# Per-head output RMS norm: squares split into float32r high and low parts and summed on the tensor engine against a float32r copy of the ones matrix

A Trainium2 kernel in raw Bass, reviewed for correctness before it was run.

## The reference

~~~python
import math
import jax
import jax.numpy as jnp
from jax import lax
import numpy as np
D_MODEL = 1024
BATCH = 1
SEQ = 512
DEPTH = 1
DEC_BATCH = 1
DEC_SEQ = 32
PAST_LEN = 256
CHUNK = 64
REC_BLOCK = CHUNK // 4
HG_HEADS = 4
HG_DK = 128
HG_DV = 128
GDN_HEADS = 4
GDN_DK = 128
GDN_DV = 128
CONV_W = 4
D_FF = -(-(8 * D_MODEL) // (3 * 256)) * 256
N_MOD = 6
EPS = 1e-6
HG_QK = HG_HEADS * HG_DK
HG_V = HG_HEADS * HG_DV
GDN_QK = GDN_HEADS * GDN_DK
GDN_V = GDN_HEADS * GDN_DV
CONV_CH = 2 * GDN_QK + GDN_V
IN_SIZES = (HG_QK, HG_QK, HG_V, HG_V, GDN_QK, GDN_QK, GDN_V, GDN_HEADS, GDN_HEADS, GDN_V, D_MODEL, D_MODEL)
D_IN = 2 * HG_QK + 2 * HG_V + 2 * GDN_QK + 2 * GDN_V + 2 * GDN_HEADS + 2 * D_MODEL
kernel_name = "hybrid_hgrn2_gdn_streaming_step"
def rmsnorm(x, w):
    xf = x.astype(jnp.float32)
    y = xf * lax.rsqrt(jnp.mean(jnp.square(xf), axis=-1, keepdims=True) + EPS)
    return (y * w.astype(jnp.float32)).astype(x.dtype)
def l2norm(x):
    xf = x.astype(jnp.float32)
    return xf * lax.rsqrt(jnp.sum(jnp.square(xf), axis=-1, keepdims=True) + EPS)
def split_cols(a, sizes):
    out, start = [], 0
    for s in sizes:
        out.append(a[..., start:start + s])
        start += s
    return out
def to_blocks(a, n_blocks):
    B, T = a.shape[:2]
    pad = [(0, 0), (0, n_blocks * REC_BLOCK - T)] + [(0, 0)] * (a.ndim - 2)
    a = jnp.pad(a, pad).reshape((B, n_blocks, REC_BLOCK) + a.shape[2:])
    return jnp.moveaxis(a, (1, 3), (0, 2))
def from_blocks(o, T):
    n, B, H, L, d = o.shape
    return o.transpose(1, 0, 3, 2, 4).reshape(B, n * L, H, d)[:, :T]
def chunk_gla(q, k, v, log_f, s0):
    T = q.shape[1]
    n = -(-T // REC_BLOCK)
    incl = jnp.tril(jnp.ones((REC_BLOCK, REC_BLOCK), dtype=bool))
    blocks = tuple(to_blocks(a.astype(jnp.float32), n) for a in (q, k, v, log_f))
    def step(S, blk):
        qc, kc, vc, gc = blk
        G = jnp.cumsum(gc, axis=2)
        rel = jnp.exp(jnp.where(incl[:, :, None], G[:, :, :, None, :] - G[:, :, None, :, :], -jnp.inf))
        A = jnp.einsum("bhtd,bhsd,bhtsd->bhts", qc, kc, rel)
        o = jnp.einsum("bhtd,bhdv->bhtv", qc * jnp.exp(G), S) + jnp.einsum("bhts,bhsv->bhtv", A, vc)
        G_last = G[:, :, -1:, :]
        S = jnp.exp(G_last[:, :, 0, :, None]) * S + jnp.einsum("bhsd,bhsv->bhdv", kc * jnp.exp(G_last - G), vc)
        return S, o
    S, o = lax.scan(step, s0.astype(jnp.float32), blocks)
    return from_blocks(o, T), S
def chunk_gated_delta(q, k, v, log_a, beta, s0):
    T = q.shape[1]
    n = -(-T // REC_BLOCK)
    dv = v.shape[-1]
    incl = jnp.tril(jnp.ones((REC_BLOCK, REC_BLOCK), dtype=bool))
    strict = jnp.tril(jnp.ones((REC_BLOCK, REC_BLOCK), dtype=bool), -1)
    eye = jnp.eye(REC_BLOCK, dtype=jnp.float32)
    blocks = tuple(to_blocks(a.astype(jnp.float32), n) for a in (q, k, v, log_a, beta))
    def step(S, blk):
        qc, kc, vc, gc, bc = blk
        G = jnp.cumsum(gc, axis=-1)
        rel = jnp.exp(jnp.where(incl, G[..., :, None] - G[..., None, :], -jnp.inf))
        M = jnp.where(strict, bc[..., :, None] * rel * jnp.einsum("bhtd,bhsd->bhts", kc, kc), 0.0)
        rhs = jnp.concatenate([bc[..., None] * vc, (bc * jnp.exp(G))[..., None] * kc], axis=-1)
        sol = lax.linalg.triangular_solve(eye + M, rhs, left_side=True, lower=True, unit_diagonal=True)
        u = sol[..., :dv] - jnp.einsum("bhtd,bhdv->bhtv", sol[..., dv:], S)
        qk = jnp.einsum("bhtd,bhsd->bhts", qc, kc) * rel
        o = jnp.einsum("bhtd,bhdv->bhtv", qc * jnp.exp(G)[..., None], S) + jnp.einsum("bhts,bhsv->bhtv", qk, u)
        S = jnp.exp(G[..., -1])[..., None, None] * S + jnp.einsum(
            "bhsd,bhsv->bhdv", kc * jnp.exp(G[..., -1:] - G)[..., None], u)
        return S, o
    S, o = lax.scan(step, s0.astype(jnp.float32), blocks)
    return from_blocks(o, T), S
def causal_conv(u, buf, w):
    T = u.shape[1]
    ext = jnp.concatenate([buf.astype(u.dtype), u], axis=1)
    y = ext[:, 0:T] * w[0]
    for j in range(1, CONV_W):
        y = y + ext[:, j:j + T] * w[j]
    return jax.nn.silu(y), ext[:, -(CONV_W - 1):]
def mixer(h, lb, s_hg, s_gdn, s_conv, w_in, hg_norm, conv_w, a_log, dt_bias, gdn_norm, w_pa, w_pb, w_out):
    B, T, _ = h.shape
    proj = h @ w_in
    hq, hf, hi, hog, gq, gk, gv, ga, gb, gz, gate_a, gate_b = split_cols(proj, IN_SIZES)
    heads = lambda a, d: a.reshape(B, T, -1, d)
    hf = hf.astype(jnp.float32)
    lb = lb.astype(jnp.float32)
    log_f = jnp.logaddexp(jnp.log(lb), jnp.log1p(-lb) + jax.nn.log_sigmoid(hf))
    k_hg = (1.0 - lb) * jax.nn.sigmoid(-hf)
    o_hg, s_hg_new = chunk_gla(heads(hq.astype(jnp.float32), HG_DK) * HG_DK ** -0.5, heads(k_hg, HG_DK),
                               heads(hi, HG_DV), heads(log_f, HG_DK), s_hg)
    o_hg = rmsnorm(o_hg, hg_norm) * jax.nn.silu(heads(hog, HG_DV).astype(jnp.float32))
    conv_out, s_conv_new = causal_conv(jnp.concatenate([gq, gk, gv], axis=-1), s_conv, conv_w)
    cq, ck, cv = split_cols(conv_out, (GDN_QK, GDN_QK, GDN_V))
    q = l2norm(heads(cq, GDN_DK)) * GDN_DK ** -0.5
    k = l2norm(heads(ck, GDN_DK))
    v = heads(cv, GDN_DV)
    log_a = -jnp.exp(a_log.astype(jnp.float32)) * jax.nn.softplus(ga.astype(jnp.float32) + dt_bias.astype(jnp.float32))
    beta = jax.nn.sigmoid(gb.astype(jnp.float32))
    o_gdn, s_gdn_new = chunk_gated_delta(q, k, v, log_a, beta, s_gdn)
    o_gdn = rmsnorm(o_gdn, gdn_norm) * jax.nn.silu(heads(gz, GDN_DV).astype(jnp.float32))
    y_a = o_hg.reshape(B, T, HG_V).astype(h.dtype) @ w_pa
    y_b = o_gdn.reshape(B, T, GDN_V).astype(h.dtype) @ w_pb
    y = jax.nn.sigmoid(gate_a) * y_a + jax.nn.sigmoid(gate_b) * y_b
    return y @ w_out, s_hg_new, s_gdn_new, s_conv_new
def swiglu(h, w_up, w_down):
    gate, up = jnp.split(h @ w_up, 2, axis=-1)
    return (jax.nn.silu(gate) * up) @ w_down
def trunk(x, c, s_hg, s_gdn, s_conv, lbs, w_ada, b_ada, norm_mix, w_in, hg_norm, conv_w, gdn_a_log,
          gdn_dt_bias, gdn_norm, w_proj_a, w_proj_b, w_out, norm_ffn, w_up, w_down, final_norm):
    new_hg, new_gdn, new_conv = [], [], []
    for l in range(DEPTH):
        mod = jax.nn.silu(c) @ w_ada[l] + b_ada[l]
        sh1, sc1, g1, sh2, sc2, g2 = [m[:, None, :] for m in jnp.split(mod, N_MOD, axis=-1)]
        h = rmsnorm(x, norm_mix[l]) * (1.0 + sc1) + sh1
        y, hg, gd, cv = mixer(h, lbs[l], s_hg[l], s_gdn[l], s_conv[l], w_in[l], hg_norm[l], conv_w[l],
                              gdn_a_log[l], gdn_dt_bias[l], gdn_norm[l], w_proj_a[l], w_proj_b[l], w_out[l])
        x = x + g1 * y
        h = rmsnorm(x, norm_ffn[l]) * (1.0 + sc2) + sh2
        x = x + g2 * swiglu(h, w_up[l], w_down[l])
        new_hg.append(hg)
        new_gdn.append(gd)
        new_conv.append(cv)
    return rmsnorm(x, final_norm), jnp.stack(new_hg), jnp.stack(new_gdn), jnp.stack(new_conv)
def setup_inputs(seed: int = 0) -> dict:
    key = jax.random.key(seed)
    ks = jax.random.split(key, 24)
    nrm = lambda k, shape, scale: jax.random.normal(k, shape, jnp.float32) * scale
    dt = jnp.exp(jax.random.uniform(ks[15], (DEPTH, GDN_HEADS), jnp.float32, math.log(1e-3), math.log(1e-1)))
    return {
        "x_prompt": nrm(ks[0], (BATCH, SEQ, D_MODEL), 1.0),
        "x_sample": nrm(ks[1], (DEC_BATCH, DEC_SEQ, D_MODEL), 1.0),
        "state_hgrn": nrm(ks[2], (DEPTH, DEC_BATCH, HG_HEADS, HG_DK, HG_DV), 0.5),
        "state_gdn": nrm(ks[3], (DEPTH, DEC_BATCH, GDN_HEADS, GDN_DK, GDN_DV), 0.1),
        "state_conv": nrm(ks[4], (DEPTH, DEC_BATCH, CONV_W - 1, CONV_CH), 1.0),
        "c_prompt": nrm(ks[5], (BATCH, D_MODEL), 1.0),
        "c_sample": nrm(ks[6], (DEC_BATCH, D_MODEL), 1.0),
        "w_ada": nrm(ks[7], (DEPTH, D_MODEL, N_MOD * D_MODEL), 0.5 * D_MODEL ** -0.5),
        "b_ada": nrm(ks[8], (DEPTH, N_MOD * D_MODEL), 0.02),
        "norm_mix": 1.0 + nrm(ks[9], (DEPTH, D_MODEL), 0.02),
        "w_in": nrm(ks[10], (DEPTH, D_MODEL, D_IN), D_MODEL ** -0.5),
        "hg_lb": nrm(ks[11], (DEPTH, HG_QK), 1.0),
        "hg_norm": 1.0 + nrm(ks[12], (DEPTH, HG_DV), 0.02),
        "conv_w": nrm(ks[13], (DEPTH, CONV_W, CONV_CH), CONV_W ** -0.5),
        "gdn_a_log": jnp.log(jax.random.uniform(ks[14], (DEPTH, GDN_HEADS), jnp.float32, 1.0, 16.0)),
        "gdn_dt_bias": dt + jnp.log(-jnp.expm1(-dt)),
        "gdn_norm": 1.0 + nrm(ks[16], (DEPTH, GDN_DV), 0.02),
        "w_proj_a": nrm(ks[17], (DEPTH, HG_V, D_MODEL), HG_V ** -0.5),
        "w_proj_b": nrm(ks[18], (DEPTH, GDN_V, D_MODEL), GDN_V ** -0.5),
        "w_out": nrm(ks[19], (DEPTH, D_MODEL, D_MODEL), D_MODEL ** -0.5),
        "norm_ffn": 1.0 + nrm(ks[20], (DEPTH, D_MODEL), 0.02),
        "w_up": nrm(ks[21], (DEPTH, D_MODEL, 2 * D_FF), D_MODEL ** -0.5),
        "w_down": nrm(ks[22], (DEPTH, D_FF, D_MODEL), D_FF ** -0.5),
        "final_norm": 1.0 + nrm(ks[23], (D_MODEL,), 0.02),
    }
def reference(x_prompt, x_sample, state_hgrn, state_gdn, state_conv, c_prompt, c_sample, w_ada, b_ada,
              norm_mix, w_in, hg_lb, hg_norm, conv_w, gdn_a_log, gdn_dt_bias, gdn_norm, w_proj_a, w_proj_b,
              w_out, norm_ffn, w_up, w_down, final_norm):
    lbs = jnp.cumsum(jax.nn.softmax(hg_lb.astype(jnp.float32), axis=0), axis=0)
    lbs = lbs - lbs[0:1]
    weights = (w_ada, b_ada, norm_mix, w_in, hg_norm, conv_w, gdn_a_log, gdn_dt_bias, gdn_norm,
               w_proj_a, w_proj_b, w_out, norm_ffn, w_up, w_down, final_norm)
    B = x_prompt.shape[0]
    zero_hg = jnp.zeros((DEPTH, B, HG_HEADS, HG_DK, HG_DV), jnp.float32)
    zero_gdn = jnp.zeros((DEPTH, B, GDN_HEADS, GDN_DK, GDN_DV), jnp.float32)
    zero_conv = jnp.zeros((DEPTH, B, CONV_W - 1, CONV_CH), x_prompt.dtype)
    y_prompt, hg_p, gdn_p, conv_p = trunk(x_prompt, c_prompt, zero_hg, zero_gdn, zero_conv, lbs, *weights)
    y_sample, hg_s, gdn_s, conv_s = trunk(x_sample, c_sample, state_hgrn, state_gdn, state_conv, lbs, *weights)
    return (y_prompt, y_sample, hg_p, gdn_p, conv_p, hg_s, gdn_s, conv_s)
_drawn_inputs = setup_inputs
def setup_inputs(seed=0):
    import zlib
    import numpy as np
    out = dict(_drawn_inputs(seed))
    spreads = {}
    factors = {'state_hgrn': 4.965, 'hg_norm': 8.0, 'gdn_norm': 8.0, 'norm_ffn': 8.0, 'final_norm': 2.903}
    for name, (base, spread) in spreads.items():
        noise = np.random.default_rng([zlib.crc32(name.encode()), seed]).standard_normal(out[name].shape)
        drawn = base * np.exp(spread * noise) if base else spread * noise
        out[name] = jnp.asarray(drawn.astype(out[name].dtype))
    for name, factor in factors.items():
        out[name] = (out[name] * factor).astype(out[name].dtype)
    return out
~~~

## The kernel before

This version passed the check below.

Parts that the change does not touch are left out, as marked.

~~~python
from contextlib import ExitStack
import numpy as np
import concourse.bass as bass
from concourse import mybir
F32 = mybir.dt.float32
F32R = mybir.dt.float32r
U32 = mybir.dt.uint32
ALU = mybir.AluOpType
ACT = mybir.ActivationFunctionType
P = 128
D = 1024
KD = D // P
SEQ, DEC = 512, 32
TOK = SEQ + DEC
HALF = TOK // 2
NH = 4
CONV_W = 4
D_FF = 2816
KF = D_FF // P
QUAD = 32
EPS = 1e-6
RAW = 4
LEVELS = 7
N_CHUNK = SEQ // P
CHUNKS = N_CHUNK + 1
FILLS = [(0, 1), (2, 3), (4,)]
QSCALE = float(P) ** -0.5
EARLY = 4
STAGES = 4
O_ORDER = [4, 5, 6, 7, 0, 1, 2, 3]
COL = dict(hq=0, hf=512, hi=1024, hog=1536, gq=2048, gk=2560, gv=3072, gagb=3584, gz=3592,
           gate_a=4104, gate_b=5128)
EXT = CONV_W - 1 + SEQ + CONV_W - 1 + DEC
CO = EXT - (CONV_W - 1)
SMP = SEQ + CONV_W - 1
VA = dict(b_ada=0, conv_w=48)
VB = dict(norm_mix=0, norm_ffn=8, final=16, hg=24, gdn=25, c=26, conv_state=42)
NA, NB = 96, 78
# ... lines 39 to 44 left out
def make_plan(t):
    jobs, groups, plan = [], [], []
    def tile(w, c0, m=P):
        return w[:, c0:c0 + m].rearrange("(k p) m -> p k m", p=P)
    def add(kind, arg, parts):
# ... lines 50 to 103 left out
    NEED = dict(g_gram=3.0, g_tok=4.0, g_x=0.9, g_y=0.9, g_t=0.2, g_w=1.0, g_u=1.2, g_o=1.6, h_diag=2.2, h_level=2.4, h_k=2.5,
# ... lines 105 to 284 left out
GROUP_USER = dict(ada="dve", gagb="act", conv="act", hi="act", hq="act", hf="act", og="act",
                  gate="act", pa="dve", pb="dve", out="dve", ffg="act", ffu="dve", down="dve")
def build(nc, t, outs):
# ... lines 288 to 319 left out
    with ctx:
        def sb(name, shape, dt=F32):
            return ctx.enter_context(nc.sbuf_tensor(name, shape, dt))
        def sem(name):
            return ctx.enter_context(nc.semaphore(name))
        masks = sb("masks", [P, LEVELS + 1, P])
        ones = sb("ones", [P, P])
        sel = sb("sel", [NH, NH, P])
        ident = masks[:, LEVELS, :]
        vecs = sb("vecs", [P, 2, P])
        vT = sb("vT", [P, NA + NB])
        c_cols = sb("c_cols", [P, KD, QUAD])
        mod = sb("mod", [P, 6 * KD, 2])
        gain = sb("gain", [P, 2, KD])
        eps = sb("eps", [P, 1])
        rn_tok = sb("rn_tok", [P, 2 * CHUNKS])
        vec4 = sb("vec4", [NH, 4])
        raw = sb("raw", [P, RAW, KD, P])
        w_hi = sb("w_hi", [P, 2, KD, P], F32R)
        w_lo = sb("w_lo", [P, 2, KD, P], F32R)
        h_at = (nc.sbuf_base + 31) // 32 * 32
        h_hi = sb("h_hi", [P, KD, TOK], F32R)
        h_lo = sb("h_lo", [P, KD, TOK], F32R)
        rn = sb("rn", [P, 2, TOK])
        sq = sb("sq", [P, 2, TOK])
        acc = sb("acc", [P, TOK])
        val = sb("val", [P, 2, TOK])
        base = (nc.sbuf_base + 31) // 32 * 32
        room = 229344 - base
        where = dict(rec=base, mix=base, ffn=base)
        def at(phase, name, shape, dt=F32, off=None):
            if off is None:
                off = where[phase]
                where[phase] = off + (int(np.prod(shape[1:])) * 4 + 31) // 32 * 32
                assert where[phase] <= base + room, (phase, name, where[phase] - base, room)
            return nc.alloc_sbuf_tensor_at(name, shape, dt, offset=off)
        row, tile = TOK * 4, CHUNKS * 2 * P * 4
        xT = at("rec", "xT", [P, KD, TOK])
        o = at("rec", "o", [P, 2 * NH, TOK])
        rows = at("rec", "rows", [NH, 4, TOK], off=base + KD * row)
        xtok = at("rec", "xtok", [P, CHUNKS, D], off=base + 45 * row)
        wada01 = at("rec", "wada01", [P, STAGES, 2, KD, 2 * P], off=base + KD * row)
        ada_rows = at("rec", "ada_rows", [P, 2, P], off=base + 40 * row)
        x_diag = at("rec", "x_diag", [P, CHUNKS, P], off=base + 41 * row)
        inp = at("rec", "inp", [P, 2, 6, TOK])
        ext = at("rec", "ext", [P, EXT])
        cy = at("rec", "cy", [P, CO])
        conv_keep = at("rec", "conv_keep", [P, 2, CONV_W - 1, 12])
        conv_rows = at("rec", "conv_rows", [2 * 12 * (CONV_W - 1), P])
        cols = at("rec", "cols", [P, CHUNKS, 2, NH])
        v_tok = at("rec", "v_tok", [P, 2, CHUNKS, 2, P])
        S = at("rec", "S", [P, 3, 2, P])
        relT = at("rec", "relT", [P, CHUNKS, 2, P])
        N = at("rec", "N", [P, CHUNKS, 2, P], off=base + 0 * tile)
        PT = at("rec", "PT", [P, CHUNKS, 2, P], off=base + 1 * tile)
        Tm = at("rec", "Tm", [P, CHUNKS, 2, P], off=base + 2 * tile)
        Um = at("rec", "Um", [P, CHUNKS, 2, P])
        X = at("rec", "X", [P, CHUNKS, 2, P])
        Wn = X
        masks_t = at("rec", "masks_t", [P, LEVELS, P])
        cols_neg = at("rec", "cols_neg", [P, CHUNKS, NH])
        where["rec"] += tile - LEVELS * P * 4 - CHUNKS * NH * 4 - 16
        kPG = at("rec", "kPG", [P, CHUNKS, 2, P])
        abc = at("rec", "abc", [P, 2, TOK], off=where["rec"] - tile)
        o_gate_h = at("rec", "o_gate_h", [P, NH, TOK], off=where["rec"] - 5 * tile)
        gate_mid = at("rec", "gate_mid", [P, 4, TOK], off=base + 44 * row)
        assert base + 48 * row <= where["rec"] and base + 44 * row >= where["rec"] - 5 * tile + NH * row
        gate_low = at("rec", "gate_low", [P, 3, TOK], off=base + 2 * tile)
        gate_one = at("rec", "gate_one", [P, 1, TOK], off=base)
        kD = at("rec", "kD", [P, CHUNKS, 2, P])
        u_tok = at("rec", "u_tok", [P, 2, P])
        elast = at("rec", "elast", [P, CHUNKS, 2])
        part_at = where["rec"]
        ada_part = at("rec", "ada_part", [P, KD, P])
        m0 = jobs[gab].m
        w_aside = dict(rec=(at("rec", "gab_hi", [P, KD, m0], F32R, off=base + 38 * row + 512),
                            at("rec", "gab_lo", [P, KD, m0], F32R, off=base + 38 * row + 512 + KD * m0 * 4)))
        o_gate_z = at("rec", "o_gate_z", [P, 2, TOK])
        def og_row(hd):
            if hd < NH:
                return o_gate_h[:, hd, :]
            return (ext[:, 0:TOK], cy[:, 0:TOK], o_gate_z[:, 0, :], o_gate_z[:, 1, :])[hd - NH]
        def gate_row(k, m):
            j = 2 * m + k
# ... lines 404 to 427 left out
        G = ctx.enter_context(nc.psum_tensor("G", [P, 2, 2, 512], F32))
        R = ctx.enter_context(nc.psum_tensor("R", [P, 4, 512], F32))
# ... lines 430 to 432 left out
        x_in = [sem(f"x_in{c}") for c in range(CHUNKS)]
        x_again = sem("x_again")
        ada_in = [sem(f"ada_in{j}") for j in range(STAGES)]
        w_in = [sem(f"w_in{n}") for n in range(RAW)]
        w_hi_done = sem("w_hi_done")
        w_lo_done = sem("w_lo_done")
        job_done = sem("job_done")
        slot_user = dict(act=sem("slot_read_act"), dve=sem("slot_read_dve"))
        fill_done = sem("fill_done")
        bank_user = dict(act=sem("bank_read_act"), dve=sem("bank_read_dve"))
        eps_set = sem("eps_set")
        c_sig = sem("c_sig")
        x_rn = sem("x_rn")
        diag_ready = sem("diag_ready")
        gain_ready = sem("gain_ready")
        acc_part = sem("acc_part")
        acc_ready = sem("acc_ready")
        sq_ready = sem("sq_ready")
        rn_ready = sem("rn_ready")
        rn_used = sem("rn_used")
        val_ready = sem("val_ready")
        hi_ready = sem("hi_ready")
        lo_ready = sem("lo_ready")
        dve_step = sem("dve_step")
        act_step = sem("act_step")
        ext_ready = sem("ext_ready")
        cy_ready = sem("cy_ready")
        conv_ready = sem("conv_ready")
        hist_zero = sem("hist_zero")
        pad_zero = sem("pad_zero")
        x_rows = sem("x_rows")
        sp_log = sem("sp_log")
        sp_ready = sem("sp_ready")
        a_ready = sem("a_ready")
        pg_ready = sem("pg_ready")
        masks_in = sem("masks_in")
        Tm_unit = sem("Tm_unit")
# ... lines 470 to 480 left out
        def fill_view(bank, cs, square=True):
            L = length(cs[0])
# ... lines 483 to 485 left out
        def feat_view(bank, cs):
            L = length(cs[0])
            return R[:, bank, 0:len(cs) * 2 * L].rearrange("p (c h t) -> p c h t", c=len(cs), h=2)
        def heads_view(slots, cs):
            L = length(cs[0])
# ... lines 491 to 508 left out
        PIECES = [(0, 0, slice(0, HALF), slice(0, HALF)),
                  (0, 1, slice(0, SEQ - HALF), slice(HALF, SEQ)),
                  (1, 1, slice(SEQ - HALF, HALF), slice(SEQ, TOK))]
        GROUPS = [slice(0, SEQ), slice(SEQ, TOK)]
# ... lines 513 to 515 left out
        Y_ORDER = [("act", 0), ("dve", 2), ("act", 1), ("dve", 3), ("dve", N_CHUNK)]
# ... lines 517 to 522 left out
        TURNS = KF // 2 - 2
# ... lines 524 to 535 left out
        def joined(x, cs):
            L = length(cs[0])
# ... lines 538 to 542 left out
        def copy_scores(dve, read, bank, n, lv):
            for k in range(len(bank_users(plan[n]))):
                cs = FILLS[k]
                b = bank(n, k)
                L = length(cs[0])
# ... lines 548 to 562 left out
        def _(sp):
            walk = Walk(sp)
            sp.dma_start(ident, t["level_masks"][:, LEVELS, :]).then_inc(ident_in, 16)
            sp.dma_start(vecs[0:48, 0, :], t["b_ada"].rearrange("l (n p) -> (l n) p", p=P)).then_inc(vec_in, 16)
            sp.dma_start(vecs[48:96, 0, :], t["conv_w"].rearrange("l j (n p) -> (l j n) p", p=P)).then_inc(vec_in, 16)
# ... lines 568 to 595 left out
            for j in range(STAGES):
                for v in range(2):
                    c0 = v * D + 2 * j * P
                    sp.dma_start(wada01[:, j, v, :, :], t["w_ada"][:, c0:c0 + 2 * P]
                                 .rearrange("(k p) m -> p k m", p=P)).then_inc(ada_in[j], 16)
            sp.dma_start(ones[:, :], t["all_ones"]).then_inc(const_in, 16)
            sp.dma_start(sel[:, :, :], t["head_select"]).then_inc(const_in, 16)
            sp.dma_start(masks[:, 0:LEVELS, :], t["level_masks"][:, 0:LEVELS, :]).then_inc(const_in, 16)
            sp.wait_ge(fill_done, last_bank[spot("x_first", N_CHUNK)] + 1)
            sp.dma_start(masks_t[:, :, :], t["level_masks_t"]).then_inc(masks_in, 16)
            for n, step in walk:
# ... lines 607 to 609 left out
            for n, (who, c) in enumerate(Y_ORDER):
                sp.wait_ge(y_scaled[who], 1 + sum(w == who for w, _ in Y_ORDER[:n]))
                sp.dma_start(y_p[0, toks(c), :] if c < N_CHUNK else y_s[0], ytok[0:length(c), c, :]).then_inc(y_out, 16)
            sp.wait_ge(y_out, 16 * CHUNKS)
# ... lines 614 to 623 left out
        def _(pool):
# ... lines 625 to 627 left out
            def load_unit():
                pool.dma_start(Tm[:, 0:N_CHUNK, :, :].rearrange("p c h t -> p (c h) t"),
                               mid(t["level_masks"][:, LEVELS, :], 2 * N_CHUNK)).then_inc(Tm_unit, 16)
                pool.dma_start(Tm[0:DEC, N_CHUNK, :, 0:DEC],
                               mid(t["level_masks"][0:DEC, LEVELS, 0:DEC], 2)).then_inc(Tm_unit, 16)
            def load_state(u):
                name = "state_gdn" if u < 2 else "state_hgrn"
# ... lines 635 to 637 left out
            for n, step in walk:
                name = step[0]
                if name == "g_sp":
                    pool.wait_ge(fill_done, last_bank[spot("ada_T", STAGES - 1)] + 1)
                    load_state(0)
                    pool.wait_ge(lo_ready, vals_before["o"])
                    load_unit()
                if name == "g_w" and step[1] == 0:
                    pool.wait_ge(fill_done, last_bank[spot("g_y", 0, LEVELS - 1)] + 1)
                    load_unit()
                if name == "g_w" and step[1] == 1:
                    pool.wait_ge(fill_done, last_bank[spot("g_x", 1, LEVELS - 1)] + 1)
                    pool.memset(N[:, :, :, :], 0.0).then_inc(at_zero, 1)
                if name == "h_diag" and step[1] == 0:
                    pool.wait_ge(fill_done, last_bank[spot("g_o", 1, N_CHUNK - 1)] + 1)
                    pool.memset(PT[:, :, :, :], 0.0).then_inc(at_zero, 1)
                if name == "x_load":
                    wait_bank(pool, last_bank[spot("h_o", 1, 3)])
                    wait_bank(pool, last_bank[spot("ada_mod", 5)])
                    pool.wait_ge(lo_ready, vals_before["y"])
                    wait_slot(pool, groups_at["pa", 1])
# ... lines 659 to 667 left out
                if name in ("g_end", "h_end"):
                    u = unit(name, step[1])
                    pair = step[1]
                    wait_bank(pool, first_fill[spot("g_o" if u < 2 else "h_o", pair, N_CHUNK - 1)])
                    for part, out in ((0, gdn_p if u < 2 else hg_p), (2, gdn_s if u < 2 else hg_s)):
                        pool.dma_start(out[0, 0, 2 * pair:2 * pair + 2].rearrange("h d v -> d h v"),
# ... lines 674 to 678 left out
        def _(act):
# ... lines 680 to 684 left out
            def ln_exp_tables():
                if loaded[0] != "ln_exp":
                    act.preload_act_table_set("natural_log_exp_and_others")
                    loaded[0] = "ln_exp"
            def link(ins):
                steps[0] += 1
                ins.then_inc(act_step, 1)
                act.wait_ge(act_step, steps[0])
            def split_weights(i):
# ... lines 694 to 706 left out
                act.activation(weights(i)[0][:, 0:job.nk, 0:job.m], raw[:, i % RAW, 0:job.nk, 0:job.m],
                               ACT.Copy).then_inc(w_hi_done, 1)
            def split_val(dst):
                v = seen["val"]
                seen["val"] += 1
                act.wait_ge(val_ready, v + 1)
                act.activation(dst, val[:, v % 2, :], ACT.Copy).then_inc(hi_ready, 1)
            def conv_silu():
                if not pend:
# ... lines 716 to 721 left out
            def rnorm(n, count):
# ... lines 723 to 727 left out
                for k, cols_ in enumerate(GROUPS):
                    act.wait_ge(fill_done, bank + k + 1)
                    act.activation(dst[:, cols_], R[:, (bank + k) % 4, 0:cols_.stop - cols_.start], ACT.Ln,
                                   bias=eps[:, 0:1], scale=1.0 / count).then_inc(bank_user["act"], 1)
                wait_bank(act, bank + 1)
                act.activation(dst, dst, ACT.Exp, scale=-0.5).then_inc(rn_ready, 1)
            def read_banks(n, k0, pieces, func=ACT.Copy, scale=1.0):
                for k, (dst, view) in enumerate(pieces):
                    act.wait_ge(fill_done, first_fill[n] + k0 + k + 1)
                    act.activation(dst, view((first_fill[n] + k0 + k) % 4), func, scale=scale)\
                        .then_inc(bank_user["act"], 1)
            def chunk_pieces(dst, square, feat=False):
                out = []
                for cs in FILLS:
                    L = length(cs[0])
# ... lines 743 to 750 left out
            for n, step in walk:
# ... lines 752 to 757 left out
                elif name == "x_sq":
# ... lines 759 to 765 left out
                    act.activation(rn_tok[0:L, CHUNKS + c:CHUNKS + c + 1], rn_tok[0:L, c:c + 1], ACT.Exp,
                                   scale=-0.5).then_inc(x_rn, 1)
                elif name == "x_first":
                    c = a[0]
# ... lines 770 to 794 left out
                elif name == "h1":
                    for k in (2 * a[0], 2 * a[0] + 1):
# ... lines 797 to 804 left out
                        for dst, done in ((val[:, v % 2, :], val_ready), (h_hi[:, k, :], hi_ready)):
                            for g, cols_ in enumerate(GROUPS):
                                ins = act.activation(dst[:, cols_], xT[:, k, cols_], ACT.Identity,
                                                     bias=mod[:, k, g:g + 1], scale=gain[:, g, k:k + 1])
                            ins.then_inc(done, 1)
                elif name == "h2":
                    for k in range(KD):
                        v = seen["val"]
                        seen["val"] += 1
                        act.wait_ge(val_ready, v + 1)
                        for g, cols_ in enumerate(GROUPS):
                            ins = act.activation(h_hi[:, k, cols_], val[:, v % 2, cols_], ACT.Identity,
                                                 bias=mod[:, 3 * KD + k, g:g + 1])
                        ins.then_inc(hi_ready, 1)
                elif name == "g_sp":
                    ln_exp_tables()
                    wait_slot(act, groups_at["gagb", 0])
                    act.activation(rows[:, 2, :], acc[QUAD:QUAD + NH, :], ACT.Exp, scale=-1.0)
                    act.wait_ge(x_rows, 1)
                    link(act.activation(rows[:, 1, :], rows[:, 1, :], ACT.Exp))
                    act.activation(rows[:, 1, :], rows[:, 1, :], ACT.Ln, bias=ones[0:NH, 0:1]).then_inc(sp_log, 1)
                elif name == "g_a":
                    ln_exp_tables()
                    act.wait_ge(sp_ready, 1)
                    act.activation(rows[:, 0, :], rows[:, 0, :], ACT.Exp, scale=vec4[:, 3:4]).then_inc(a_ready, 1)
                elif name == "g_sq":
                    if seen["conv"] in (conv_no[a] + 1, 12):
                        conv_silu()
                elif name == "g_bcast":
                    read_banks(n, 0, [(abc[:, h, 0:SEQ], lambda b: R[:, b, 0:SEQ]) for h in range(2)])
                    read_banks(n, 2, [(abc[:, :, SEQ:TOK], lambda b: R[:, b, 0:2 * DEC]
                                       .rearrange("p (h t) -> p h t", h=2))])
                elif name in ("g_tok", "h_v"):
                    if seen["conv"] == conv_no.get((a[0], 5), -1) + 1:
                        conv_silu()
                    read_banks(n, 0, chunk_pieces(v_tok[:, a[0]], False))
                elif name == "g_x" and a[1]:
                    read_banks(n, 0, chunk_pieces(X, True)[:len(bank_users(step))])
                elif name == "g_t":
                    read_banks(n, 0, chunk_pieces(Um, True)[:len(bank_users(step))])
                elif name == "g_w":
                    read_banks(n, 0, chunk_pieces(Wn, False, feat=True), scale=-1.0)
                elif name == "h_k":
                    read_banks(n, 0, chunk_pieces(kD, False))
                elif name in ("g_o", "h_o"):
                    h0 = (NH if name[0] == "g" else 0) + 2 * a[0]
                    c, L = a[1], length(a[1])
# ... lines 852 to 871 left out
                elif name == "y_out":
                    act.wait_ge(tok_rn, 1)
                    wait_bank(act, last_bank[spot("y_t", KD - 1)])
                    for who, c in Y_ORDER:
                        if who == "act":
                            act.activation(ytok[:, c, :], ytok[:, c, :], ACT.Identity,
                                           scale=rn_tok[:, 2 * c:2 * c + 1]).then_inc(y_scaled["act"], 1)
                elif name == "evac":
                    g = a[0]
# ... lines 881 to 908 left out
                    elif kind in ("hi", "hq"):
# ... lines 910 to 912 left out
                        act.activation(halves(dst), slot_view(g), ACT.Copy,
                                       scale=QSCALE if kind == "hq" else 1.0).then_inc(slot_user["act"], 1)
                    elif kind == "hf":
                        pair, h = arg
# ... lines 917 to 921 left out
                    elif kind == "og":
                        if arg == NH:
                            act.wait_ge(cy_ready, 12)
                        elif arg == 0:
                            wait_bank(act, last_bank[spot("g_o", 1, 3)])
                        wait_group(act, g)
                        loaded[0] = "silu"
                        act.activation(halves(og_row(arg)), slot_view(g), ACT.Silu)\
                            .then_inc(slot_user["act"], 1)
                    elif kind == "gate":
                        k, m = (0, 1)[arg[0] == "b"], arg[1]
                        if m == 0:
                            wait_bank(act, last_bank[spot("g_o", 1, 3)])
                        elif m == EARLY:
                            act.wait_ge(conv_sent, 32)
# ... lines 937 to 961 left out
        def _(dve):
# ... lines 963 to 965 left out
            seen = dict(val=0, conv=0, u=0, s=0)
            def link(ins):
                steps[0] += 1
                ins.then_inc(dve_step, 1)
# ... lines 970 to 972 left out
            def split_weights(i):
# ... lines 974 to 984 left out
                dve.tensor_tensor(lo, raw[:, i % RAW, 0:job.nk, 0:job.m], hi.bitcast(F32),
                                  ALU.subtract).then_inc(w_lo_done, 1)
            def low_parts(keep=0):
                while len(later) > keep:
# ... lines 989 to 1015 left out
            def copy_masked(n, dst, mask, lv):
                for k in range(len(bank_users(plan[n]))):
                    cs = FILLS[k]
                    b = bank(n, k)
                    L = length(cs[0])
# ... lines 1021 to 1042 left out
            for n, step in walk:
# ... lines 1044 to 1068 left out
                elif name == "x_first":
# ... lines 1070 to 1073 left out
                    else:
                        wait_bank(dve, last_bank[spot("x_first", 3)])
                        wait_bank(dve, last_bank[n])
                elif name == "sums":
                    mean_rn = rnorm(n)
# ... lines 1079 to 1092 left out
                elif name == "ada_mod":
                    for k in range(2):
# ... lines 1095 to 1099 left out
                        read(ins)
                    wait_bank(dve, last_bank[n])
                    c = a[0] * KD
                    dve.tensor_tensor(mod[:, c:c + KD, :], mod[:, c:c + KD, :], bc(vT[:, c:c + KD], 2), ALU.add)
# ... lines 1104 to 1167 left out
                elif name == "g_sq":
                    pair, k = a
                    dve.wait_ge(conv_ready, conv_no[pair, k] + 1)
                    x = inp[:, pair, k, :]
                    dve.tensor_tensor(sq[:, sq_no[n] % 2, :], x, x, ALU.mult).then_inc(sq_ready, 1)
                elif name == "g_norm":
                    pair, k = a
# ... lines 1175 to 1178 left out
                elif name == "g_rel":
                    pair = a[0]
                    wait_bank(dve, last_bank[spot("g_bcast", pair)])
                    for c in range(CHUNKS):
                        L = length(c)
# ... lines 1184 to 1187 left out
                elif name == "g_gram":
                    pair = a[0]
                    for k, cs in enumerate(FILLS):
                        b = bank(n, k)
                        L = length(cs[0])
# ... lines 1193 to 1199 left out
                    for k, cs in enumerate(FILLS):
                        b = bank(n, 3 + k)
                        L = length(cs[0])
# ... lines 1203 to 1229 left out
                elif name == "g_y":
# ... lines 1231 to 1233 left out
                    else:
                        wait_bank(dve, last_bank[spot("g_t", pair, lv - 1)])
                        copy_masked(n, Um, masks, lv)
                elif name == "g_u":
                    pair, c = a
                    L = length(c)
                    b = bank(n, 0)
                    if seen["u"]:
                        dve.wait_ge(fill_done, last_bank[max(i for i in range(n) if plan[i][0] == "g_o")] + 1)
                    seen["u"] += 1
                    read(dve.tensor_tensor(u_tok[0:L, :, :], R[0:L, b, 0:2 * P].rearrange("p (h v) -> p h v", h=2),
                                           bc(cols[0:L, c, 0, 2 * pair:2 * pair + 2], P), ALU.mult))
                elif name in ("g_o", "h_o"):
# ... lines 1247 to 1251 left out
                    if c == N_CHUNK:
                        dve.wait_ge(state_in, 16 * (u + 1))
                        dve.wait_ge(fill_done, last_bank[n] + 1)
                    if seen["s"]:
                        wait_bank(dve, last_state(n))
# ... lines 1257 to 1268 left out
                elif name == "h_diag":
                    dve.wait_ge(at_zero, a[0] + 1)
                    copy_scores(dve, read, bank, n, LEVELS)
                    q, f = inp[:, a[0], 0:2, :], inp[:, a[0], 4:6, :]
                    wait_slot(dve, last_group(("hf", "hq"), a[0]))
                    dve.tensor_tensor(q, q, f, ALU.mult).then_inc(hg_ready, 1)
                elif name == "h_level":
                    pair, lv = a
                    copy_scores(dve, read, bank, n, lv)
                    h = 1 << lv
                    end = TOK if lv < 5 else SEQ
                    q, k, f = (inp[:, pair, s:s + 2, 0:end].rearrange("p n (b x t) -> p n b x t", x=2, t=h)
                               for s in (0, 2, 4))
                    dve.wait_ge(hg_ready, order[n] + pair + 1)
                    for hd in range(2):
                        dve.tensor_tensor(q[:, hd, :, 1, :], q[:, hd, :, 1, :], bc(f[:, hd, :, 0, h - 1], h), ALU.mult)
                        ins = dve.tensor_tensor(k[:, hd, :, 0, :], k[:, hd, :, 0, :], bc(f[:, hd, :, 1, h - 1], h), ALU.mult)
                    link(ins)
                    dve.tensor_tensor(f[:, :, :, 1, h - 1], f[:, :, :, 1, h - 1], f[:, :, :, 0, h - 1],
                                      ALU.mult).then_inc(hg_ready, 1)
                elif name == "o_sq":
                    hd = a[0]
                    wait_bank(dve, last_bank[spot("h_o" if hd < NH else "g_o", hd % NH // 2, 3)])
                    dve.tensor_tensor(sq[:, sq_no[n] % 2, :], o[:, hd, :], o[:, hd, :], ALU.mult).then_inc(sq_ready, 1)
                elif name == "onorm":
                    hd = a[0]
                    w = NA + (VB["hg"] if hd < NH else VB["gdn"])
                    dve.scalar_tensor_tensor(o[:, hd, :], o[:, hd, :], vT[:, w:w + 1], rnorm(n),
                                             ALU.mult, ALU.mult).then_inc(rn_used, 1)
                elif name == "ogate":
                    hd = a[0]
                    if hd == O_ORDER[0]:
                        dve.wait_ge(conv_sent, 32)
                        dve.wait_ge(rn_used, norms[n])
                    x = new_val(o_hi[:, hd, :], o_lo[:, hd, :])
                    wait_slot(dve, groups_at["og", hd])
                    dve.tensor_tensor(x, o[:, hd, :], og_row(hd), ALU.mult).then_inc(val_ready, 1)
                    low_parts(1)
                elif name == "y_out":
                    dve.wait_ge(tok_rn, 1)
                    wait_bank(dve, last_bank[spot("y_t", KD - 1)])
                    for who, c in Y_ORDER:
                        if who == "dve":
                            L = length(c)
                            dve.tensor_scalar(ytok[0:L, c, :], ytok[0:L, c, :], rn_tok[0:L, 2 * c:2 * c + 1], None,
                                              ALU.mult).then_inc(y_scaled["dve"], 1)
                elif name == "evac":
# ... lines 1316 to 1345 left out
                    elif kind in ("out", "down"):
                        wait_group(dve, g)
                        v = 2 if kind == "out" else 5
                        if kind == "out" and arg == 0:
                            wait_bank(dve, last_bank[len(plan) - 1 - plan[::-1].index(("x_in", KD - EARLY - 1))])
                        for grp, half, inside, cols_ in PIECES:
                            ins = dve.scalar_tensor_tensor(xT[:, arg, cols_], G[:, s, half, inside],
# ... lines 1353 to 1357 left out
                        if kind == "down":
                            if arg >= 2:
                                dve.wait_ge(fill_done, last_bank[spot("y_t", arg - 2)] + 1)
                            dve.tensor_scalar(val[:, arg % 2, :], xT[:, arg, :],
                                              vT[:, NA + VB["final"] + arg:NA + VB["final"] + arg + 1], None,
# ... lines 1363 to 1370 left out
        def _(pe):
# ... lines 1372 to 1380 left out
            def products(*parts, ks=None):
                for k in range(jobs[parts[0][0]].nk) if ks is None else ks:
                    for i, half in parts:
# ... lines 1384 to 1397 left out
                        if k == job.nk - 1 and half == 1:
                            ins.then_inc(job_done, 1)
            def mm(out, lhsT, rhs, start=True, stop=True):
                return lambda b: pe.matmul(out(b), lhsT, rhs, start=start, stop=stop, skip_group_check=True)
            def tr(out, in_):
                return lambda b: pe.transpose(out(b), in_, ident[0:in_.shape[0], 0:in_.shape[0]])
            def each(cs):
                return [(i, c, h) for i, c in enumerate(cs) for h in range(2)]
            def sums_of(n, k, x):
                fill(n, k, [mm(lambda b: R[:, b, 0:SEQ], ones[:, :], x[:, 0:SEQ])])
                fill(n, k + 1, [mm(lambda b: R[:, b, 0:DEC], ones[:, :], x[:, SEQ:TOK])])
            def wait_lv(pair, lv):
                wait_bank(pe, last_bank[spot("g_y", pair, lv)])
            pe.wait_ge(ident_in, 16)
            for n, step in walk:
# ... lines 1413 to 1471 left out
                elif name == "ada_rows":
                    pe.wait_ge(c_sig, 1)
                    pe.wait_ge(ada_in[a[0]], 32)
                    fill(n, 0, [mm(lambda b, q=q: R[q * QUAD:(q + 1) * QUAD, b, 0:P], c_cols[:, k, :],
                                   wada01[:, a[0], q // 2, k, q % 2 * P:(q % 2 + 1) * P], k == 0, k == KD - 1)
                                for k in range(KD) for q in range(4)])
# ... lines 1478 to 1480 left out
                elif name == "ada_mod":
                    wait_slot(pe, groups_at["ada", (a[0], KD // 2 - 1)])
                    for k in range(2):
                        fill(n, k, [tr(lambda b, j=j: R[:, b, j * P:(j + 1) * P], ada_part[:, 4 * k + j, :])
                                    for j in range(4)])
                elif name == "sums":
                    for k, cols_ in enumerate(GROUPS):
                        def added(b, x, last):
                            pe.wait_ge(acc_ready if last else acc_part, 1)
                            return pe.matmul(R[:, b, 0:cols_.stop - cols_.start], ones[:, :], x[:, cols_],
                                             start=not last, stop=last, skip_group_check=True)
                        fill(n, k, [lambda b: added(b, acc, False), lambda b: added(b, sq[:, 0, :], True)])
                elif name == "tok_sums":
                    pe.wait_ge(acc_ready, 2)
                    fill(n, 0, [mm(lambda b, c=c: R[0:length(c), b, 2 * c:2 * c + 2], acc[:, toks(c)], ones[:, 0:2])
                                for c in range(CHUNKS)])
                elif name in ("g_norm", "onorm"):
                    pe.wait_ge(sq_ready, head_norms[n] + 1)
                    sums_of(n, 0, sq[:, head_norms[n] % 2, :])
                elif name == "g_rows":
                    pe.wait_ge(pg_ready, 1)
                    fill(n, 0, [tr(lambda b, c=c, j=j: R[0:length(c), b, c * 8 + 4 * j:c * 8 + 4 * j + 4],
                                   rows[:, (2, 3)[j], toks(c)]) for c in range(CHUNKS) for j in range(2)])
                elif name == "g_bcast":
                    pair = a[0]
                    for h in range(2):
                        fill(n, h, [mm(lambda b: R[:, b, 0:SEQ], sel[:, 2 * pair + h, :], rows[:, 0, 0:SEQ])])
                    fill(n, 2, [mm(lambda b, h=h: R[:, b, h * DEC:(h + 1) * DEC], sel[:, 2 * pair + h, :],
                                   rows[:, 0, SEQ:TOK]) for h in range(2)])
                elif name == "g_gram":
                    pair = a[0]
                    pe.wait_ge(rn_used, max(norms[spot("g_norm", pair, k)] for k in range(4)) + 1)
                    q, k_ = inp[:, pair, 0:2, :], inp[:, pair, 2:4, :]
                    for j, y in enumerate((k_, q)):
                        for k, cs in enumerate(FILLS):
                            fill(n, 3 * j + k, [mm(lambda b, i=i, h=h, cs=cs: fill_view(b, cs)[:, i, h, :],
                                                   k_[:, h, toks(c)], y[:, h, toks(c)]) for i, c, h in each(cs)])
                elif name in ("g_tok", "h_v"):
# ... lines 1519 to 1559 left out
                elif name == "g_w":
                    pair = a[0]
                    wait_lv(pair, LEVELS - 1)
                    wait_bank(pe, first_fill[spot("g_tok", pair)] + 5)
                    for k, cs in enumerate(FILLS):
# ... lines 1565 to 1567 left out
                elif name == "g_u":
                    pair, c = a
                    L = length(c)
                    u = unit(name, pair)
                    wait_bank(pe, last_bank[spot("g_w", pair)])
                    wait_bank(pe, last_bank[spot("g_tok", pair)])
                    if c == N_CHUNK:
                        pe.wait_ge(state_in, 16 * (u + 1))
# ... lines 1576 to 1585 left out
                elif name in ("g_o", "h_o"):
                    pair, c = a
                    L = length(c)
                    u = unit(name, pair)
                    s_at = 2 if c == N_CHUNK else c % 2
                    if name == "g_o":
                        wait_bank(pe, last_bank[spot("g_u", pair, c)])
                        kt, vt, sc = kD, (lambda h: u_tok[0:L, h, :]), PT
                    else:
                        wait_bank(pe, last_bank[spot("h_k", pair)])
                        if c == N_CHUNK:
                            pe.wait_ge(state_in, 16 * (u + 1))
# ... lines 1598 to 1620 left out
                elif name == "h_k":
                    pair = a[0]
                    pe.wait_ge(hg_ready, (LEVELS + 1) * (pair + 1))
                    for k, cs in enumerate(FILLS):
                        fill(n, k, [tr(lambda b, i=i, h=h, cs=cs: fill_view(b, cs, False)[:, i, h, :],
# ... lines 1626 to 1634 left out
_INS = ["x_prompt", "x_sample", "state_hgrn", "state_gdn", "state_conv", "c_prompt", "c_sample", "w_ada",
        "b_ada", "norm_mix", "w_in", "hg_lb", "hg_norm", "conv_w", "gdn_a_log", "gdn_dt_bias", "gdn_norm",
        "w_proj_a", "w_proj_b", "w_out", "norm_ffn", "w_up", "w_down", "final_norm"]
_OUTS = [(1, SEQ, D), (1, DEC, D), (1, 1, NH, P, P), (1, 1, NH, P, P), (1, 1, CONV_W - 1, 12 * P),
# ... lines 1639 to 1649 left out
def kernel(**inputs):
# ... lines 1651 to 1654 left out
    for name, value in [*((n, inputs[n]) for n in _INS), *constants().items()]:
        a = np.ascontiguousarray(value)
        arrays[f"in_{name}"] = a
        t[name] = nc.dram_tensor(f"in_{name}", a.shape, mybir.dt.from_np(a.dtype), kind="ExternalInput").ap()
# ... lines 1659 to 1661 left out
    outs = [nc.dram_tensor(f"out_{i}", shape, F32, kind="ExternalOutput").ap() for i, shape in enumerate(_OUTS)]
# ... lines 1663 to 1666 left out
~~~

## The change

The sums of squares behind the eight output-head norms move from plain fp32 matmuls to two float32r passes. ScalarE writes the rounded square into `sq_hi`, VectorE writes the remainder into `sq_lo`, and TensorE accumulates both against `ones_r`. No SBUF is added: `sq_hi` reuses `val`, `sq_lo` replaces `sq` in place, and `ones_r` takes spare bytes in the tile that holds `masks_t` and `cols_neg`. ScalarE prepares `ones_r` once, at `g_w` of pair 1.

~~~diff
--- before.py
+++ after.py
@@ -340,11 +340,15 @@
         h_at = (nc.sbuf_base + 31) // 32 * 32
         h_hi = sb("h_hi", [P, KD, TOK], F32R)
         h_lo = sb("h_lo", [P, KD, TOK], F32R)
         rn = sb("rn", [P, 2, TOK])
+        sq_at = (nc.sbuf_base + 31) // 32 * 32
         sq = sb("sq", [P, 2, TOK])
+        sq_lo = nc.alloc_sbuf_tensor_at("sq_lo", [P, 2, TOK], F32R, offset=sq_at)
         acc = sb("acc", [P, TOK])
+        val_at = (nc.sbuf_base + 31) // 32 * 32
         val = sb("val", [P, 2, TOK])
+        sq_hi = nc.alloc_sbuf_tensor_at("sq_hi", [P, 2, TOK], F32R, offset=val_at)
         base = (nc.sbuf_base + 31) // 32 * 32
         room = 229344 - base
         where = dict(rec=base, mix=base, ffn=base)
         def at(phase, name, shape, dt=F32, off=None):
@@ -377,9 +381,10 @@
         X = at("rec", "X", [P, CHUNKS, 2, P])
         Wn = X
         masks_t = at("rec", "masks_t", [P, LEVELS, P])
         cols_neg = at("rec", "cols_neg", [P, CHUNKS, NH])
-        where["rec"] += tile - LEVELS * P * 4 - CHUNKS * NH * 4 - 16
+        ones_r = at("rec", "ones_r", [P, P], F32R)
+        where["rec"] += tile - LEVELS * P * 4 - CHUNKS * NH * 4 - 16 - P * 4
         kPG = at("rec", "kPG", [P, CHUNKS, 2, P])
         abc = at("rec", "abc", [P, 2, TOK], off=where["rec"] - tile)
         o_gate_h = at("rec", "o_gate_h", [P, NH, TOK], off=where["rec"] - 5 * tile)
         gate_mid = at("rec", "gate_mid", [P, 4, TOK], off=base + 44 * row)
@@ -447,8 +452,10 @@
         gain_ready = sem("gain_ready")
         acc_part = sem("acc_part")
         acc_ready = sem("acc_ready")
         sq_ready = sem("sq_ready")
+        sq_hi_ready = sem("sq_hi_ready")
+        ones_r_ready = sem("ones_r_ready")
         rn_ready = sem("rn_ready")
         rn_used = sem("rn_used")
         val_ready = sem("val_ready")
         hi_ready = sem("hi_ready")
@@ -822,8 +829,15 @@
                     act.activation(rows[:, 2, :], acc[QUAD:QUAD + NH, :], ACT.Exp, scale=-1.0)
                     act.wait_ge(x_rows, 1)
                     link(act.activation(rows[:, 1, :], rows[:, 1, :], ACT.Exp))
                     act.activation(rows[:, 1, :], rows[:, 1, :], ACT.Ln, bias=ones[0:NH, 0:1]).then_inc(sp_log, 1)
+                elif name == "o_sq":
+                    hd = a[0]
+                    wait_bank(act, last_bank[spot("h_o" if hd < NH else "g_o", hd % NH // 2, 3)])
+                    act.activation(sq_hi[:, sq_no[n] % 2, :], o[:, hd, :], ACT.Square).then_inc(sq_hi_ready, 1)
+                elif name == "g_w" and a[0] == 1:
+                    read_banks(n, 0, chunk_pieces(Wn, False, feat=True), scale=-1.0)
+                    act.activation(ones_r[:, :], ones[:, :], ACT.Copy).then_inc(ones_r_ready, 1)
                 elif name == "g_a":
                     ln_exp_tables()
                     act.wait_ge(sp_ready, 1)
                     act.activation(rows[:, 0, :], rows[:, 0, :], ACT.Exp, scale=vec4[:, 3:4]).then_inc(a_ready, 1)
@@ -1288,9 +1302,12 @@
                                       ALU.mult).then_inc(hg_ready, 1)
                 elif name == "o_sq":
                     hd = a[0]
                     wait_bank(dve, last_bank[spot("h_o" if hd < NH else "g_o", hd % NH // 2, 3)])
-                    dve.tensor_tensor(sq[:, sq_no[n] % 2, :], o[:, hd, :], o[:, hd, :], ALU.mult).then_inc(sq_ready, 1)
+                    j = sq_no[n] % 2
+                    link(dve.tensor_tensor(sq[:, j, :], o[:, hd, :], o[:, hd, :], ALU.mult))
+                    dve.wait_ge(sq_hi_ready, sum(x[0] == "o_sq" for x in plan[:n]) + 1)
+                    dve.tensor_tensor(sq_lo[:, j, :], sq[:, j, :], sq_hi[:, j, :].bitcast(F32), ALU.subtract).then_inc(sq_ready, 1)
                 elif name == "onorm":
                     hd = a[0]
                     w = NA + (VB["hg"] if hd < NH else VB["gdn"])
                     dve.scalar_tensor_tensor(o[:, hd, :], o[:, hd, :], vT[:, w:w + 1], rnorm(n),
@@ -1495,9 +1512,17 @@
                     fill(n, 0, [mm(lambda b, c=c: R[0:length(c), b, 2 * c:2 * c + 2], acc[:, toks(c)], ones[:, 0:2])
                                 for c in range(CHUNKS)])
                 elif name in ("g_norm", "onorm"):
                     pe.wait_ge(sq_ready, head_norms[n] + 1)
-                    sums_of(n, 0, sq[:, head_norms[n] % 2, :])
+                    j = head_norms[n] % 2
+                    if name == "g_norm":
+                        sums_of(n, 0, sq[:, j, :])
+                    else:
+                        pe.wait_ge(ones_r_ready, 1)
+                        for k, cols_ in enumerate(GROUPS):
+                            m = cols_.stop - cols_.start
+                            fill(n, k, [mm(lambda b: R[:, b, 0:m], ones_r[:, :], sq_hi[:, j, cols_], True, False),
+                                        mm(lambda b: R[:, b, 0:m], ones_r[:, :], sq_lo[:, j, cols_], False, True)])
                 elif name == "g_rows":
                     pe.wait_ge(pg_ready, 1)
                     fill(n, 0, [tr(lambda b, c=c, j=j: R[0:length(c), b, c * 8 + 4 * j:c * 8 + 4 * j + 4],
                                    rows[:, (2, 3)[j], toks(c)]) for c in range(CHUNKS) for j in range(2)])
~~~

## The check

The check is the build for the chip, then a run in the instruction-level simulator with its race detector on. The run must end, and the outputs must be finite and agree with the reference within bounds. The ways it can end:

A. it passes
B. a data race: two accesses to the same memory (SBUF, PSUM or DRAM) that nothing orders, a PSUM bank conflict among them
C. a semaphore race: a wait that different increments can meet, or an increment or clear that is not ordered with a wait and can change what the wait sees
D. deadlock or hang: instructions wait on each other for ever, whether the build finds the cycle, the simulator stops, or the run times out
E. NaN or inf turns up in an output or on the way
F. wrong values: finite, but they differ from the reference by more than the check allows
G. a read of memory that was never written or still holds another tile's data, or an access out of bounds
H. the build refuses the kernel: no space, an operand or instruction that the hardware rules do not allow, or a check of the builder such as low-precision accumulation
I. the chip stops the program with an error

## The review, before the run

**Placement of `ones_r` (highest risk).** All offsets are from `base`, with `row` = 2176 and `tile` = 5120.
- `xT`, `o` and `inp` take 28 rows, so `ext` starts at 60928.
- Then `cy` is at 63136, `conv_keep` 65344, `conv_rows` 65632, `cols` 66144, `v_tok` 66304 and `S` 76544.
- `relT` is at 79616, `Um` 84736, `X` 89856, `masks_t` 94976 and `cols_neg` 98560 (80 bytes, padded to 96).
- `ones_r` therefore occupies 98656–99168. The corrected increment still puts `kPG` at 100096, so the rest of the layout does not move.

The gap is not free for the whole phase. `gate_mid = at("rec", "gate_mid", [P, 4, TOK], off=base + 44 * row)` covers 95744–104448. Its row 1 is 97920–100096, so `ones_r` is exactly `gate_mid[:, 1, 184:312]`. The assert beside it checks only `where["rec"]` and `o_gate_h`; it cannot see `ones_r`.

**Lifetimes.** `ones_r` is written once, at `g_w` of pair 1, and must survive until the eighth `onorm`. Early gate rows (`m < EARLY`) go into `gate_mid`, `gate_low` and `gate_one`, which together have eight rows. The visible guard on the first is `wait_bank(act, last_bank[spot("g_o", 1, 3)])`, which is after `ones_r` is written.

The choice of storage says these gates are evacuated while the HGRN steps run. They sit in dead GDN buffers, and `gate_one` sits in `N`, which HGRN pair 0 uses. Heads 0–3 are normalised only after `h_o`. Nothing makes the gate write wait for `onorm`, and nothing rewrites `ones_r`.

**Effect.** If the gate lands first, the stationary operand holds gate activations instead of 1.0. `pe.wait_ge(ones_r_ready, 1)` still passes, since it records only the original copy. Each output partition then gets a differently weighted sum. If these are sigmoids, as in the reference, the weights average about 0.5 and `rn` comes out roughly 1.4 times too large. The values stay finite, and the error runs through `o`, the `w_pa` projection and y.

The overwrite may well be ordered. ScalarE's gate write precedes its later `Square`, then come `sq_hi_ready`, VectorE, `sq_ready` and PE. That gives deterministic wrong numbers. If the gate evacuation falls between one head's `o_sq` and its `onorm`, PE's read and ScalarE's write are unordered, which is a race. The plan order is not shown, so a clean run remains possible if that row is evacuated after all norms.

**`sq_hi` over `val`.** The `h1` low parts finish long before, through the projections that consume `h_lo`. `ogate` writes `val` again only after `dve.wait_ge(rn_used, norms[n])`, and each norm has waited for its PE fill. Safe.

**`sq_hi` slot reuse.** ScalarE's `rnorm` waits on `fill_done` before a later `o_sq` takes the same slot, provided the plan keeps the two-slot distance `sq` already needed. Safe.

**`sq_lo` over `sq`.** The square is linked before the subtraction, and the subtraction is elementwise in place. `sq_ready` now follows the subtraction, so PE sees both parts. Safe.

**Semaphore counts.** There is one `sq_hi_ready` increment per `o_sq`, and VectorE waits for the number of earlier ones plus one. `sq_ready` stays at one per square. `ones_r_ready` is 1 against 1. VectorE's new wait on ScalarE follows plan order, so no cycle appears.

**Write after read on `o`.** `onorm` overwrites `o` only after VectorE has waited for that head's `Square`. Safe.

**PSUM.** Each bank gets one start matmul and one stop matmul over the same columns, 512 or 32 fp32. The PSUM page of the Trainium skill allows 512 fp32 per bank. Safe.

**Build.** `F32R` outputs from ScalarE and VectorE, and `bitcast(F32)`, repeat the existing weight split. The new `g_w` branch precedes the general one and still reads its banks.

**Numerics.** A high part plus a rounded remainder is ample for a norm when the ones are intact.

**Least trusted place:** `ones_r = at("rec", "ones_r", [P, P], F32R)`, because `gate_mid` owns the same bytes.

A 0.13, B 0.13, C 0.01, D 0.02, E 0.02, F 0.62, G 0.03, H 0.03, I 0.01

Forecast: F

## The result

The version read memory that it had not written, or went out of bounds.

~~~text
RuntimeError: Attempt to read data for sbuf tensor ones_r_74 (id: 51) accessed memory that's potentially conflicting with
  - gate_mid_78 (line 359, 
~~~

## The repair

A later version passed the same check. Against the failing version:

~~~diff
--- before.py
+++ after.py
@@ -320,19 +320,21 @@
     with ctx:
         def sb(name, shape, dt=F32):
             return ctx.enter_context(nc.sbuf_tensor(name, shape, dt))
         def sem(name):
             return ctx.enter_context(nc.semaphore(name))
         masks = sb("masks", [P, LEVELS + 1, P])
         ones = sb("ones", [P, P])
         sel = sb("sel", [NH, NH, P])
         ident = masks[:, LEVELS, :]
+        vecs_at = (nc.sbuf_base + 31) // 32 * 32
         vecs = sb("vecs", [P, 2, P])
+        ones_r = nc.alloc_sbuf_tensor_at("ones_r", [P, P], F32R, offset=vecs_at)
         vT = sb("vT", [P, NA + NB])
         c_cols = sb("c_cols", [P, KD, QUAD])
         mod = sb("mod", [P, 6 * KD, 2])
         gain = sb("gain", [P, 2, KD])
         eps = sb("eps", [P, 1])
         rn_tok = sb("rn_tok", [P, 2 * CHUNKS])
         vec4 = sb("vec4", [NH, 4])
         raw = sb("raw", [P, RAW, KD, P])
         w_hi = sb("w_hi", [P, 2, KD, P], F32R)
@@ -376,20 +378,19 @@
         relT = at("rec", "relT", [P, CHUNKS, 2, P])
         N = at("rec", "N", [P, CHUNKS, 2, P], off=base + 0 * tile)
         PT = at("rec", "PT", [P, CHUNKS, 2, P], off=base + 1 * tile)
         Tm = at("rec", "Tm", [P, CHUNKS, 2, P], off=base + 2 * tile)
         Um = at("rec", "Um", [P, CHUNKS, 2, P])
         X = at("rec", "X", [P, CHUNKS, 2, P])
         Wn = X
         masks_t = at("rec", "masks_t", [P, LEVELS, P])
         cols_neg = at("rec", "cols_neg", [P, CHUNKS, NH])
-        ones_r = at("rec", "ones_r", [P, P], F32R)
-        where["rec"] += tile - LEVELS * P * 4 - CHUNKS * NH * 4 - 16 - P * 4
+        where["rec"] += tile - LEVELS * P * 4 - CHUNKS * NH * 4 - 16
         kPG = at("rec", "kPG", [P, CHUNKS, 2, P])
         abc = at("rec", "abc", [P, 2, TOK], off=where["rec"] - tile)
         o_gate_h = at("rec", "o_gate_h", [P, NH, TOK], off=where["rec"] - 5 * tile)
         gate_mid = at("rec", "gate_mid", [P, 4, TOK], off=base + 44 * row)
         assert base + 48 * row <= where["rec"] and base + 44 * row >= where["rec"] - 5 * tile + NH * row
         gate_low = at("rec", "gate_low", [P, 3, TOK], off=base + 2 * tile)
         gate_one = at("rec", "gate_one", [P, 1, TOK], off=base)
         kD = at("rec", "kD", [P, CHUNKS, 2, P])
         u_tok = at("rec", "u_tok", [P, 2, P])
~~~

## Which parts matter

Each of these was run through the same check:

- only the part of the repair at lines 329 to 330 (from `vecs = sb("vecs", [P, 2, P])`) of the failing version: read memory that it had not written, or went out of bounds, as before

## Why

The cause is the home given to `ones_r`. The line `ones_r = at("rec", "ones_r", [P, P], F32R)` takes the bytes after `cols_neg`. Counted from `base`, `masks_t` starts at 94976, `cols_neg` at 98560, and `ones_r` covers 98656 to 99168.

`gate_mid = at("rec", "gate_mid", [P, 4, TOK], off=base + 44 * row)` covers 95744 to 104448. Its row 1 is 97920 to 100096, so `ones_r` lies wholly inside that row. The assert after it compares the row range only with the end of `o_gate_h` and with `where["rec"]`, which at that point is the end of `kPG`, so the build says nothing.

Sharing bytes is not refused in itself. `kPG` and `abc` also overlap `gate_mid`, and the version before the change passed. Their data is finished with before the gates arrive. The data in `ones_r` is not.

The order of events is this:
- ScalarE fills `ones_r` once, at `g_w` of pair 1, and raises `ones_r_ready`.
- After `wait_bank(act, last_bank[spot("g_o", 1, 3)])`, ScalarE evacuates early gates, and those bytes become `gate_mid` data.
- TensorE, at an `onorm`, passes `pe.wait_ge(ones_r_ready, 1)`. That wait proves only that the copy once happened.
- TensorE reads `ones_r` as the stationary operand. The simulator finds bytes that belong to another tensor and stops, naming `ones_r_74` and `gate_mid_78`.

The repair allocates `ones_r` at the start of `vecs`, with `vecs_at` and `alloc_sbuf_tensor_at`. It needs 512 bytes per partition, and `vecs` has 1024. `vecs` receives `b_ada`, `conv_w` and other vectors at the start, and no visible line writes it later, so the ones survive to the last norm. The data is now intact at every read, so this cures the fault and does not merely quiet the checker.

The part run decides which lines count. With only the `vecs` lines added, the later `ones_r = at("rec", ...)` still rebinds the name, the kernel still uses the old bytes, and the run fails as before. Deleting that line is therefore a necessary part of this repair. Deleting it alone was not run, and would leave the name undefined.

Dropping `- P * 4` from the increment is bookkeeping that goes with the deletion: `kPG` stays at 100096 in both versions. If it were kept, `kPG` and whatever is placed from `where["rec"]` after it would move down by 512 bytes, and `o_gate_h` would start at 79104, inside `S` (76544 to 79616), with the assert still satisfied (not run). It has no part in the reported fault.

The evidence does not settle which gate evacuation wrote the row or which head's `onorm` read first. The message is cut off, so the list of conflicting tensors may go on. The ordering of the last read of `vecs` before the copy sits in lines left out; the passing run vouches for it.

## On a chip

It would do harm on a chip: nothing in the code restores the ones, so TensorE would weight the squares with gate values and the norms would come out wrong, finite if the gate values are finite and positive, with nothing in the kernel to report it. This rests on the code and the address arithmetic; no run on a chip is shown.

## The review in hindsight

The review found the cause. It worked out that "`ones_r` is exactly `gate_mid[:, 1, 184:312]`", saw that the assert could not notice, saw that `ones_r_ready` protects only the first copy, and named the right line as the least trusted.

It then chose the wrong letter. The step was "That gives deterministic wrong numbers", after "The values stay finite". It assumed the simulator would carry out the read and let the wrong sums reach the comparison. But `ones_r` and `gate_mid` are separate tensors on the same bytes, and reading one after the other was written is a read that "still holds another tile's data", which is case G by its own wording. The simulator tracks whose bytes they are, so the read stops the run before any output is compared. Having established the overlap and judged that the gate write may well be ordered before the PE read, the review should have put most of its chance on G instead of 0.03.

Its checks of `sq_hi`, `sq_lo`, the semaphore counts and the PSUM groups hold up: the repair left them alone and the later version passed.

## What to carry to other kernels

When a constant is placed in spare bytes of a hand-laid-out region, list every other tensor that covers those bytes, explicit offsets included, and compare its writes and reads with the span from the constant's write to the constant's last read. A semaphore raised when the constant was written does not protect it afterwards. In this simulator an overwritten SBUF alias that a matmul reads under its old name, with the overwrite ordered before the read, stops as a refused read before it can show up as wrong values. When moving such a tensor, remove the old binding too: adding a new home changed nothing while the later assignment still won.
